# A change to a kernel

A Trainium2 kernel in raw Bass. Each change is traced through the code before it is run; then its result is given, and at the end why.

## The inputs

From the reference program:

~~~python
D_MODEL = 1024
BATCH = 1
SEQ = 1024
DEPTH = 1
DEC_BATCH = 8
DEC_SEQ = 8
PAST_LEN = 1024
PAGE_SIZE = 128
N_META = 16
HEAD_DIM = 64
N_HEADS_A = 8
N_HEADS_B = 8
N_IDX_HEADS = 8
IDX_DIM = 64
TOP_K_MAX = 256
Q_BLOCK = 128
ROPE_THETA = 10000.0
D_FF = 2816
CONV_W = 3
RMS_EPS = 1e-6
WIDTH_A = N_HEADS_A * HEAD_DIM
WIDTH_B = N_HEADS_B * HEAD_DIM
SPLIT_SIZES = (WIDTH_A, WIDTH_A, WIDTH_A, N_IDX_HEADS * IDX_DIM, IDX_DIM, N_IDX_HEADS,
               WIDTH_B, WIDTH_B, WIDTH_B, D_MODEL, D_MODEL)
IN_WIDTH = sum(SPLIT_SIZES)
kernel_name = 'hybrid_dsa_stickbreaking_convffn_step'
_drawn_inputs = setup_inputs
def setup_inputs(seed: int = 0) -> dict:
    key = jax.random.key(seed)
    ks = jax.random.split(key, 24)
    n_pages = PAST_LEN // PAGE_SIZE
    n_phys = (DEC_BATCH * n_pages * 5) // 4
    nrm = lambda k, shape, scale: jax.random.normal(k, shape, jnp.float32) * scale
    page_table = jax.random.permutation(ks[8], n_phys)[:DEC_BATCH * n_pages]
    page_table = page_table.reshape(DEC_BATCH, n_pages).astype(jnp.int32)
    return {
        'x_prompt': nrm(ks[0], (BATCH, SEQ, D_MODEL), 1.0),
        'x_sample': nrm(ks[1], (DEC_BATCH, DEC_SEQ, D_MODEL), 1.0),
        'cache_k_a': nrm(ks[2], (DEPTH, n_phys, PAGE_SIZE, N_HEADS_A, HEAD_DIM), 1.0),
        'cache_v_a': nrm(ks[3], (DEPTH, n_phys, PAGE_SIZE, N_HEADS_A, HEAD_DIM), 1.0),
        'cache_k_idx': nrm(ks[4], (DEPTH, n_phys, PAGE_SIZE, IDX_DIM), 1.0),
        'cache_k_b': nrm(ks[5], (DEPTH, n_phys, PAGE_SIZE, N_HEADS_B, HEAD_DIM), 1.0),
        'cache_v_b': nrm(ks[6], (DEPTH, n_phys, PAGE_SIZE, N_HEADS_B, HEAD_DIM), 1.0),
        'state_conv': nrm(ks[7], (DEPTH, DEC_BATCH, CONV_W - 1, D_FF), 1.0),
        'page_table': page_table,
        'meta_tokens': nrm(ks[9], (N_META, D_MODEL), 1.0),
        'g_attn': 1.0 + nrm(ks[10], (DEPTH, D_MODEL), 0.02),
        'w_in': nrm(ks[11], (DEPTH, D_MODEL, IN_WIDTH), D_MODEL ** -0.5),
        'w_branch_a': nrm(ks[12], (DEPTH, WIDTH_A, D_MODEL), WIDTH_A ** -0.5),
        'w_branch_b': nrm(ks[13], (DEPTH, WIDTH_B, D_MODEL), WIDTH_B ** -0.5),
        'w_o': nrm(ks[14], (DEPTH, D_MODEL, D_MODEL), D_MODEL ** -0.5),
        'g_ffn': 1.0 + nrm(ks[15], (DEPTH, D_MODEL), 0.02),
        'w_up': nrm(ks[16], (DEPTH, D_MODEL, 2 * D_FF), D_MODEL ** -0.5),
        'conv_w': nrm(ks[17], (DEPTH, CONV_W, D_FF), CONV_W ** -0.5),
        'conv_b': nrm(ks[18], (DEPTH, D_FF), 0.02),
        'w_down': nrm(ks[19], (DEPTH, D_FF, D_MODEL), D_FF ** -0.5),
        'g_final': 1.0 + nrm(ks[20], (D_MODEL,), 0.02),
    }
def setup_inputs(seed=0):
    import zlib
    import numpy as np
    out = dict(_drawn_inputs(seed))
    spreads = {}
    factors = {'g_attn': 2.88, 'g_ffn': 2.851, 'conv_b': 5.402, 'g_final': 2.923}
    for name, (base, spread) in spreads.items():
        noise = np.random.default_rng([zlib.crc32(name.encode()), seed]).standard_normal(out[name].shape)
        drawn = base * np.exp(spread * noise) if base else spread * noise
        out[name] = jnp.asarray(drawn.astype(out[name].dtype))
    for name, factor in factors.items():
        out[name] = (out[name] * factor).astype(out[name].dtype)
    return out
~~~

## The kernel

This version passes the check below. Parts that the changes do not touch are left out, as marked.

~~~python
from contextlib import ExitStack, contextmanager
import numpy as np
import concourse.bass as bass
import concourse.mybir as mybir
F32 = mybir.dt.float32
F32R = mybir.dt.float32r
BF16 = mybir.dt.bfloat16
I32 = mybir.dt.int32
ALU = mybir.AluOpType
ACT = mybir.ActivationFunctionType
AX = mybir.AxisListType
P = 128
D = 1024
# ... lines 14 to 17 left out
NB, NQ = 8, 8
PAST = 1024
PAGE = 128
PAGES = PAST // PAGE
HEADS = 8
HD = 64
PAIRS = HEADS // 2
# ... lines 25 to 30 left out
ROWS = NT * P
# ... lines 32 to 35 left out
SK = PAST + NQ
HQ = HEADS * NQ
# ... lines 38 to 45 left out
    def __init__(self, sem, n=0):
        self.sem, self.n = sem, n
# ... lines 48 to 63 left out
def norm_project(nc, ctx, load_rows, x_ring, square, gain, sums, gamma, ident, ident_in, hi, lo, constants, constants_in, w_in,
                 cos, sin, w_raw, raw_in, proj, behind, index_loads):
    def sb(name, shape, dt=F32):
        return ctx.enter_context(nc.sbuf_tensor(f"np_{name}", shape, dt, align_bytes=64))
    def sem(name):
        return nc.alloc_semaphore(f"np_{name}")
    XR, RING, OUTS, SQUARED_FIRST, ROTARY_LAG = 5, 4, 6, 5, 3
# ... lines 71 to 86 left out
    rows_in = [sem(f"rows_in{t}") for t in range(NT)]
    stored = [sem(f"stored{b}") for b in range(OUTS)]
    gain_in, squared, newton, rooted, normed, tables_in = (sem(n) for n in ("gain_in", "squared", "newton", "rooted", "normed",
                                                                            "tables_in"))
    turns, hi_out, lo_out, hi_made, lo_made, products, multiplied, evacuated = (
        sem(n) for n in ("turns", "hi_out", "lo_out", "hi_made", "lo_made", "products", "multiplied", "evacuated"))
# ... lines 93 to 289 left out
def projections(nc, ctx, tag, w_in, cos, sin, hi, lo, w_raw, raw_in, done, first, proj, head, plain_pairs, behind, selection, load_ahead, load_between=None):
    def sb(name, shape, dt=F32):
        return ctx.enter_context(nc.sbuf_tensor(f"{tag}_{name}", shape, dt, align_bytes=64))
    def sem(name):
        return nc.alloc_semaphore(f"{tag}_{name}")
# ... lines 295 to 308 left out
    stored = [sem(f"stored{s}") for s in range(RING)]
# ... lines 310 to 441 left out
        def _(pe):
            def body(k, two, following):
                for s in range(2):
                    width = two[s][1]
                    wait_split(pe, k, s)
                    for t in range(NT):
                        v = NT * s + t
                        if not (is_first(k) and v < RING):
                            pe.wait_ge(evacuated[v % RING], 3 * k + v // RING)
                        at = slice(t * P, (t + 1) * P)
                        out = acc[v % RING][:, 0:width]
                        for c in range(KC):
                            pe.matmul(out, hi[:, c, at], w_hi[s][:, c, 0:width], start=c == 0, stop=False)
                            pe.matmul(out, hi[:, c, at], w_lo[s][:, c, 0:width], start=False, stop=False)
                            ins = pe.matmul(out, lo[:, c, at], w_hi[s][:, c, 0:width], start=False, stop=c == KC - 1)
                        ins.then_inc(products, 1)
            pairs(pe, body)
class Steps:
    def __init__(self, sem, per, unit=1):
        self.sem, self.per, self.unit = sem, per, unit
# ... lines 462 to 470 left out
    for (steps, _, _), value in zip(waits, values):
# ... lines 472 to 474 left out
class IndexLoads:
    UNITS = NB // 2
    ALL_IN = 16 * 2 * PAGES
    ROWS_IN = 16 * (HEADS + 1)
    WEIGHTS_IN = 16 * 2 * HEADS
    def __init__(self, nc, ctx, pages, cache, proj):
        self.nc, self.pages, self.cache, self.sample_rows = nc, pages, cache, proj[S_ROW:ROWS, :]
        self.new_keys = ctx.enter_context(nc.sbuf_tensor("si_new_keys", [NQ, NB, HD], F32))
        self.q_rows = ctx.enter_context(nc.sbuf_tensor("si_q_rows", [HQ, NB, HD], F32))
        self.w_rows = ctx.enter_context(nc.sbuf_tensor("si_w_rows", [P, self.UNITS], F32))
        self.rows_in, self.weights_in = (nc.alloc_semaphore(f"si_{n}") for n in ("rows_in", "weights_in"))
# ... lines 486 to 512 left out
class PromptRows:
    def __init__(self, nc, ctx, proj):
        def sb(name, shape):
            return ctx.enter_context(nc.sbuf_tensor(f"pi_{name}", shape, F32, align_bytes=64))
        self.tiled = proj.rearrange("(t p) n -> p t n", p=P)
        self.q, self.k, self.w = sb("q_rows", [P, NT, P]), sb("k_rows", [P, NT, 2, HD]), sb("w_in_rows", [P, NT, HEADS])
        self.keys_in, self.weights_in, self.rows_in, self.zeroed = (nc.alloc_semaphore(f"pi_{n}") for n in (
# ... lines 520 to 527 left out
def sample_index(nc, ctx, loads, rows, sel16, later, ident, scores_out, scores):
    def sb(name, shape, dt=F32):
        return ctx.enter_context(nc.sbuf_tensor(f"si_{name}", shape, dt, align_bytes=64))
    def sem(name):
        return nc.alloc_semaphore(f"si_{name}")
    CH = chunks(SK, SK // 3)
    NC, NU = len(CH), loads.UNITS
    new_keys, q_rows, w_rows = loads.new_keys, loads.q_rows, loads.w_rows
    keys_t = [sb(f"keys_t{b}", [P, SK]) for b in range(2)]
    q_t = [sb(f"q_t{b}", [P, HQ]) for b in range(2)]
# ... lines 538 to 543 left out
    rows_in, weights_in, padded, stored = loads.rows_in, loads.weights_in, sem("padded"), sem("stored")
    weights_set, turns, turned_out, dotted, relued, summed, sums_out = (
        sem(x) for x in ("weights_set", "turns", "turned_out", "dotted", "relued", "summed", "sums_out"))
# ... lines 547 to 550 left out
        def _(sp):
            rows.load(sp)
            sp.wait_ge(padded, NU)
            for u in range(NU):
                sp.wait_ge(sums_out, NC * (u + 1))
                sp.dma_start(scores_out[2 * NQ * u:2 * NQ * (u + 1), :], total[u][:]).then_inc(stored, 16)
            sp.wait_ge(stored, 16 * NU)
        @block.gpsimd
        def _(pool):
            for u in range(NU):
                pool.memset(total[u][:, SK:NP_ROWS], LEAST).then_inc(padded, 1)
            pool.memset(scores[:], 0.0).then_inc(rows.zeroed, 1)
# ... lines 563 to 630 left out
        def _(dve):
            dve.wait_ge(weights_in, loads.WEIGHTS_IN)
            for u in range(NU):
                ins = dve.tensor_scalar(weigh[u][:], sel16[:], w_rows[:, u:u + 1], HEADS ** -0.5, ALU.mult, ALU.mult)
            ins.then_inc(weights_set, 1)
            for u in range(NU):
                for c, (a, n) in enumerate(CH):
                    v = NC * u + c
                    dve.wait_ge(summed, v + 1)
                    if c < NC - 1:
                        dve.tensor_copy(total[u][:, a:a + n], sums[v % 2][:, 0:n]).then_inc(sums_out, 1)
                    else:
                        dve.tensor_copy(total[u][:, a:PAST], sums[v % 2][:, 0:PAST - a])
                        dve.tensor_tensor(total[u][:, PAST:SK], sums[v % 2][:, PAST - a:n], later[:],
                                          ALU.add).then_inc(sums_out, 1)
# ... lines 646 to 648 left out
def prompt_index(nc, ctx, rows, sample_scores, ident, scores, w_raw, raw_in, first):
    def sb(name, shape, dt=F32):
        return ctx.enter_context(nc.sbuf_tensor(f"pi_{name}", shape, dt, align_bytes=64))
    def sem(name):
        return nc.alloc_semaphore(f"pi_{name}")
# ... lines 654 to 656 left out
    NU, ND, RING, NR = len(UNITS), len(DOTS), 6, 4
    GROUPS = [(0, 4), (4, 4), (8, 1)]
    q_rows, k_rows, w_in_rows = rows.q, rows.k, rows.w
    q_t = sb("q_t", [P, ROWS])
# ... lines 661 to 665 left out
    keys_in, weights_in, rows_in = rows.keys_in, rows.weights_in, rows.rows_in
    keys_turned, keys_out, scaled, samples_in = sem("keys_turned"), sem("keys_out"), sem("scaled"), sem("samples_in")
    zeroed = rows.zeroed
    selected = sem("selected")
    turns = Steps(sem("turns"), len(GROUPS))
    q_out = Steps(sem("q_out"), len(GROUPS))
    dotted = Steps(sem("dotted"), ND)
# ... lines 673 to 676 left out
        def _(sp):
            for i in range(1, PAIRS):
                sp.wait_ge(turns.sem, turns.at(i, -1))
                rows.load_queries(sp, i)
            sp.wait_ge(zeroed, 1)
            sp.dma_start(scores[S_AT:P, SCORE_AT[NT - 1]:SCORES_W], sample_scores).then_inc(samples_in, 16)
            sp.wait_ge(samples_in, 16)
        @block.gpsimd
        def _(pool):
            pool.wait_ge(added.sem, added.at(PAIRS - 1, NU - 1))
            for t in INDEX_TILES:
                r = tile_rows(t)
                at = scores[0:r, SCORE_AT[t] + t * P:SCORE_AT[t] + t * P + r]
                ins = pool.affine_select(out=at, in_=at, compare_op=ALU.is_ge, fill=LEAST, base=0,
                                         pattern=[[-1, r]], channel_multiplier=1)
            ins.then_inc(selected, 1)
            pool.wait_ge(selected, 1)
# ... lines 694 to 743 left out
        def _(dve):
            added.credit(dve)
            dve.wait_ge(weights_in, 16)
            dve.tensor_scalar(w_rows[:], w_in_rows[:], HEADS ** -0.5, None, ALU.mult).then_inc(scaled, 1)
            first.take_low(dve, w_raw, 0)
            first.take_low(dve, w_raw, 1)
            dve.wait_ge(scaled, 1)
            dve.wait_ge(zeroed, 1)
            last = [max(c for c, d in enumerate(DOTS) if d[0] == u) for u in range(NU)]
            with dve.Fori(0, PAIRS) as i:
                for u, (t, hh) in enumerate(UNITS):
                    r, w = tile_rows(t), key_width(t)
                    dve.wait_ge(relued.sem, relued.at(i, last[u]))
                    dve.wait_ge(added.sem, added.at(i, u - 1 if hh else u + 1 - NU))
                    total = scores[0:r, SCORE_AT[t]:SCORE_AT[t] + w]
                    dve.scalar_tensor_tensor(total, relu[u % NR][0:r, 0:w], w_rows[0:r, t, bass.ds(2 * i + hh, 1)],
                                             total, ALU.mult, ALU.add).then_inc(added.sem, 1)
class FirstWeights:
    LOADED = 3
    PARTS = 2
    def __init__(self, nc, ctx):
        self.hi, self.lo = (ctx.enter_context(nc.sbuf_tensor(f"pr_w_{n}0", [P, KC, 512], F32R, side="right", align_bytes=64))
                            for n in ("hi", "lo"))
        self.high_out, self.made = nc.alloc_semaphore("pr_first_high"), nc.alloc_semaphore("pr_first_made")
# ... lines 768 to 775 left out
class Bisection:
# ... lines 777 to 780 left out
    def __init__(self, nc, ctx, scores):
        n = len(INDEX_TILES)
        self.flags = ctx.enter_context(nc.sbuf_tensor("bi_flags", [P, SCORES_W], BF16, align_bytes=64))
        def sb(name, dt=F32):
            return ctx.enter_context(nc.sbuf_tensor(f"bi_{name}", [P, n], dt))
# ... lines 786 to 839 left out
class Selection:
# ... lines 841 to 843 left out
    def __init__(self, nc, ctx, search, spare):
# ... lines 845 to 847 left out
        self.low_half, self.high_half, self.carry = (
            ctx.enter_context(nc.sbuf_tensor(f"tk_{n}", [P, len(INDEX_TILES)], I32))
# ... lines 850 to 886 left out
        ins = self.search.count_tile(dve, j, ALU.is_le)
# ... lines 888 to 920 left out
def stick(nc, ctx, proj, ident, q_rows, k_rows, qk_in, selection, sample_mask, load_ahead, out_t):
    def sb(name, shape, dt=F32):
        return ctx.enter_context(nc.sbuf_tensor(f"st_{name}", shape, dt, align_bytes=64))
    def sem(name):
        return nc.alloc_semaphore(f"st_{name}")
# ... lines 926 to 948 left out
    q_t = [sb(f"q_t{b}", [P, ROWS]) for b in range(2)]
# ... lines 950 to 962 left out
    stored = [sem(f"stored{b}") for b in range(2)]
    made, taken, scanned, weighed, turns, turns_out, used, o_out = (
        sem(x) for x in ("made", "taken", "scanned", "weighed", "turns", "turns_out", "used", "o_out"))
# ... lines 966 to 974 left out
    with nc.Block() as block:
# ... lines 976 to 999 left out
        def _(pool):
            pool.memset(forbidden[:], 0.0).then_inc(mask_made, 1)
            pool.wait_ge(mask_made, 1)
            pool.affine_select(out=forbidden[:], in_=forbidden[:], compare_op=ALU.is_gt, fill=NEG, base=0,
                               pattern=[[-1, P]], channel_multiplier=1).then_inc(mask_made, 1)
            pool.tensor_copy(spread_one[:], ident[:]).then_inc(mask_made, 1)
            selection.allow_all(pool)
            for g in range(NG):
                r, w = tile_rows(g % NT), key_width(g % NT)
                for hh in range(2):
                    pool.wait_ge(scanned, 2 * g + hh + 1)
                    x = prob[g % R][hh][0:r, 0:w - 1]
                    pool.tensor_tensor(x, x, rest[g % R][hh][0:r, 1:w], ALU.mult).then_inc(weighed, 1)
# ... lines 1013 to 1091 left out
        def _(act):
# ... lines 1093 to 1114 left out
            def take_turn(c):
                g, hh, k0, n = TURNS[c]
                r, w = tile_rows(g % NT), tile_rows(k0)
                if g >= 2 and c == turns_of[g][0]:
                    act.wait_ge(used, g - 1)
                act.wait_ge(turns, c + 1)
                act.activation(prob_t[g % 2][hh][0:w, k0:k0 + n, 0:r], turned[c % NTB][0:w, 0:n, 0:r],
                               ACT.Copy).then_inc(turns_out, 1)
            def evacuate(i, k):
                first, last = O_GROUPS[k]
                act.wait_ge(used, i * NT + last)
                if k == 0 and i >= 2:
                    act.wait_ge(stored[i % 2], 16 * (i // 2))
                w = min(last * P, NP_ROWS) - first * P
                act.activation(o_all[i % 2][:, first * P:first * P + w], o[:, 0:w], ACT.Copy).then_inc(o_out, 1)
# ... lines 1130 to 1146 left out
        def _(dve):
            dve.memset(unread[:], 1.0).then_inc(unread_set, 1)
            dve.wait_ge(unread_set, 1)
            for n in range(NG):
                r, w = tile_rows(n % NT), key_width(n % NT)
                for hh in range(2):
                    dve.wait_ge(taken, max(c for c, h2, _, _ in scores_of[n] if h2 == hh) + 1)
# ... lines 1154 to 1160 stand in the diff
        return nc.alloc_semaphore(f"sp_{name}")
    NS, NTB, R, TURN_LAG, USE_LAG = 4, 2, 3, 2, 3
    NG = PAIRS * NT
# ... lines 1164 to 1187 left out
    q_t, k_t = sb("q_t", [P, ROWS]), sb("k_t", [P, ROWS])
# ... lines 1189 to 1193 left out
    part = [sb(f"part{b}", [P, 2]) for b in range(R)]
    o_all = sb("o_all", [P, ROWS])
    banks = [ctx.enter_context(nc.psum_tensor(f"sp_banks{b}", [P, 512], F32)) for b in range(NS)]
# ... lines 1197 to 1205 stand in the diff
    def woven(n):
        beside = turns_of[n - TURN_LAG] if TURN_LAG <= n < NG + TURN_LAG else []
        if n >= NG:
# ... lines 1209 to 1211 left out
    with nc.Block() as block:
        @block.sync
        def _(sp):
            def load_qk(i):
                sp.dma_start(q_rows[:], tiled[:, :, O_QA + P * i:O_QA + P * (i + 1)]).then_inc(rows_in, 16)
                sp.dma_start(k_rows[:], tiled[:, :, O_KA + P * i:O_KA + P * (i + 1)]).then_inc(rows_in, 16)
            def store(i):
                sp.wait_ge(o_out, (i + 1) * len(O_GROUPS))
                sp.dma_start(out_t[i, :, 0:NP_ROWS], o_all[:, 0:NP_ROWS]).then_inc(stored, 16)
            def load_ahead(i):
                if i == 0:
                    sp.wait_ge(loads.numbers_in, 16)
                    numbers.extend(loads.page_numbers(sp, h) for h in range(2))
                    loads.load_rows(sp, loads.A)
                    loads.load_rows(sp, loads.B)
                    loads.load_masks(sp)
                if i < 3:
                    loads.load_keys(sp, i, numbers[i % 2])
                if i >= 1:
                    loads.load_values(sp, i - 1, numbers[(i - 1) % 2])
            numbers = []
            loads.load_numbers(sp)
            for i in range(PAIRS):
                if i >= 2:
                    sp.wait_ge(used, (i - 1) * NT)
                sp.dma_start(v_rows[i % 2][:], tiled[:, :, O_VA + P * i:O_VA + P * (i + 1)]).then_inc(v_in[i % 2], 16)
                if i + 1 < PAIRS:
                    sp.wait_ge(qk_turned, (i + 1) * len(QK))
                    load_qk(i + 1)
                if i >= 1:
# ... lines 1242 to 1248 stand in the diff
                if c >= NS:
                    what, k = in_bank[c - NS]
                    pe.wait_ge(qk_out if what == "copy" else masked, k + 1)
            def turn_qk(i, b):
                what, t0, n = QK[b]
                c = copies_of[i, b]
                if b == 0:
                    pe.wait_ge(rows_in, 32 * (i + 1))
                bank_free(c)
                for t in range(t0, t0 + n):
                    for k, rows in enumerate([q_rows, k_rows] if what == "both" else [q_rows if what == "q" else k_rows]):
                        at = (t - t0 + k) * P
                        ins = pe.transpose(banks[c % NS][:, at:at + P], rows[:, t, :], ident[:])
                ins.then_inc(qk_turned, 1)
            def score(g, k):
# ... lines 1264 to 1267 left out
                pe.wait_ge(qk_out, len(QK) * i + max([0, 2, 4][t // 4], [1, 3, 4][last_key]) + 1)
                for c, _, _, hh, a, w in two:
                    bank_free(c)
                for c, _, _, hh, a, w in two:
                    pe.matmul(banks[c % NS][:, 0:w], q_t[half(hh), t * P:(t + 1) * P], k_t[half(hh), a:a + w],
                              start=True, stop=True).then_inc(dotted, 1)
            def turn(c):
                g, hh, k0, n = TURNS[c]
                r = tile_rows(g % NT)
                pe.wait_ge(shared, 2 * g + hh + 1)
                if c >= NTB:
                    pe.wait_ge(turns_out, c - NTB + 1)
# ... lines 1280 to 1366 left out
        def _(dve):
# ... lines 1368 to 1384 left out
            def divide(g):
# ... lines 1386 to 1388 left out
                if g >= R:
                    dve.wait_ge(shared, 2 * (g - R + 1))
                dve.reciprocal(part[g % R][0:r, :], total[g % R][0:r, :]).then_inc(parted, 1)
                dve.wait_ge(parted, g + 1)
                for hh in range(2):
                    x = prob[g % R][hh][0:r, 0:w]
                    dve.tensor_scalar(x, x, part[g % R][0:r, hh:hh + 1], None, ALU.mult).then_inc(shared, 1)
            def evacuate(i, k):
                first, last = O_GROUPS[k]
                dve.wait_ge(used, i * NT + last)
                if k == 0 and i:
                    dve.wait_ge(stored, 16 * i)
                w = min(last * P, NP_ROWS) - first * P
                dve.tensor_copy(o_all[:, first * P:first * P + w], o[(i * len(O_GROUPS) + k) % 2][:, 0:w]).then_inc(o_out, 1)
# ... lines 1403 to 1411 left out
class SampleLoads:
# ... lines 1413 to 1417 left out
    ROWS_IN = 16 * (2 * 2 * HEADS + 4)
    MASKS_IN = 16 * 2 * HEADS
    def __init__(self, nc, ctx, proj, caches, pages, sample_mask):
        def sb(name, shape, dt=F32):
            return ctx.enter_context(nc.sbuf_tensor(f"sa_{name}", shape, dt, side="right", align_bytes=64))
        def sem(name):
            return nc.alloc_semaphore(f"sa_{name}")
        self.caches, self.pages, self.sample_mask = caches, pages, sample_mask
        self.sample_rows = proj[S_ROW:ROWS, :]
        self.keys = [sb(f"keys{r}", [P, PAGES, WB]) for r in range(self.RING)]
        self.values = [sb(f"values{r}", [P, PAGES, WB]) for r in range(self.RING)]
        self.page_no = sb("page_no", [1, NB * PAGES], I32)
        self.q_rows = [sb(f"q_rows{b}", [P, NB // 2, HD]) for b in range(2)]
# ... lines 1431 to 1437 stand in the diff
        sp.dma_start(self.page_no[:], self.pages).then_inc(self.numbers_in, 16)
    def load_rows(self, sp, b):
        for p in range(PAIRS):
            for s in range(2):
                for hh in range(2):
                    at, col = p * (P // PAIRS) + s * 16 + hh * NQ, self.COLS[b][0] + (2 * p + hh) * HD
                    sp.dma_start(self.q_rows[b][at:at + NQ, :, :], self.sample_rows[:, col:col + HD]
                                 .rearrange("(i s q) d -> q i s d", s=2, q=NQ)[:, :, s, :]).then_inc(self.rows_in, 16)
        sp.dma_start(self.new_keys[b][:], self.sample_rows[:, self.COLS[b][1]:self.COLS[b][1] + WB]).then_inc(self.rows_in, 16)
        sp.dma_start(self.new_values[b][0:NB * NQ, :],
                     self.sample_rows[:, self.COLS[b][2]:self.COLS[b][2] + WB]).then_inc(self.rows_in, 16)
# ... lines 1449 to 1459 left out
    def load_half(self, sp, h, numbers, to, cache, sem):
# ... lines 1461 to 1463 left out
    def load_keys(self, sp, h, numbers):
        self.load_half(sp, h, numbers, self.keys, self.caches[h // 2 % 2][0], self.keys_in)
    def load_values(self, sp, h, numbers):
        self.load_half(sp, h, numbers, self.values, self.caches[h // 2 % 2][1], self.values_in)
def sample_attn(nc, ctx, loads, own2, spread, mine, strict, forbid, ident, out_ts, all_out, stored, next_weights, next_place, next_in,
                load_next):
    def sb(name, shape, dt=F32):
        return ctx.enter_context(nc.sbuf_tensor(f"sa_{name}", shape, dt, align_bytes=64))
    def sem(name):
        return nc.alloc_semaphore(f"sa_{name}")
    A, B = 0, 1
    NU, RING, HALVES, IN_HALF = NB, loads.RING, loads.HALVES, loads.IN_HALF
    QUAD = P // PAIRS
    keys, values, q_rows, masks = loads.keys, loads.values, loads.q_rows, loads.masks
    new_keys, new_values = loads.new_keys, loads.new_values
    rows_in, masks_in, keys_in, values_in = loads.rows_in, loads.masks_in, loads.keys_in, loads.values_in
    q_t = [[sb(f"q_t{b}_{s}", [P, NB // 2, PAIRS, QUAD]) for s in range(2)] for b in range(2)]
# ... lines 1481 to 1488 stand in the diff
    own = sb("own", [P, 2, HD])
# ... lines 1490 to 1496 stand in the diff
                                               sem("log_a"))
    powered, shared, new_spread, new_turned, new_out = (sem("powered"), sem("shared"), sem("new_spread"),
                                                        sem("new_turned"), sem("new_out"))
    weighed, own_kept, summed, collected = sem("weighed"), sem("own_kept"), sem("summed"), sem("collected")
    def flat(b):
        return z[b][:].rearrange("p a n -> p (a n)")[:, 0:SK]
# ... lines 1503 to 1512 left out
    with nc.Block() as block:
        @block.sync
        def _(sp):
            page_regs = {}
            def numbers(h):
                s = 2 * (h // 4) + h % 2
                if s not in page_regs:
# ... lines 1520 to 1527 stand in the diff
            load_keys(RING)
            load_keys(RING + 1)
            for h in range(RING + 2, HALVES):
                load_keys(h)
# ... lines 1532 to 1537 stand in the diff
            load_next(sp)
            for b in range(2):
                sp.wait_ge(collected, NU - 1 + b)
# ... lines 1541 to 1557 stand in the diff
                if u:
                    pool.wait_ge(new_turned, u)
                pool.tensor_tensor(prob_new[:], prob[b][:, None, PAST:SK].to_broadcast([P, NB, NQ]),
                                   mine[:, u // 2, :, None].to_broadcast([P, NB, NQ]), ALU.mult).then_inc(new_spread, 1)
        @block.tensor
        def _(pe):
            def turn(h, j):
# ... lines 1565 to 1568 left out
                for p in range(PAIRS):
                    ins = pe.transpose(turned[g % 2][:, cols(p)], keys[h % RING][:, j, cols(p)], ident[:])
                ins.then_inc(turns[g % 2], 1)
            def score(h, c):
# ... lines 1573 to 1587 left out
                ins.then_inc(dotted, 1)
            def turn_probs(u):
                b = u % 2
                pe.wait_ge(powered, u + 1)
                for k in range(2):
                    g = prob_group(u, k)
                    pe.wait_ge(emptied[k], g // 2)
                    for j in range(4):
                        ins = pe.transpose(turned[k][:, cols(j)], prob[b][:, cols(4 * k + j)], ident[:])
                    ins.then_inc(turns[k], 1)
                pe.wait_ge(new_spread, u + 1)
                pe.transpose(z[b][0:NB * NQ, 2, P:2 * P], prob_new[:].rearrange("p s q -> p (s q)"),
                             ident[:]).then_inc(new_turned, 1)
            def weigh(u):
                b = u % 2
# ... lines 1603 to 1608 stand in the diff
                    for j in range(PAGES):
                        for p in range(PAIRS):
                            ins = pe.matmul(z[b][quad(p), 0, 0:P], prob_t[s][:, j, p, :], values[h % RING][:, j, cols(p)],
                                            start=s == 0 and j == 0, stop=False)
                    if s == 1:
                        for p in range(PAIRS):
                            ins = pe.matmul(z[b][quad(p), 0, 0:P], prob_new_t[:, quad(p)], new_values[b][:, cols(p)],
                                            start=False, stop=True)
                    ins.then_inc(weighed, 1)
            def sum_heads(u):
                b = u % 2
# ... lines 1620 to 1626 stand in the diff
                    ins = pe.transpose(turned[b][:, cols(i)], q_wide[b][:, i, :, :].rearrange("p a d -> p (a d)"), ident[:])
                ins.then_inc(turns[b], 1)
            for b in range(2):
                pe.wait_ge(emptied[b], 1)
                for p in range(PAIRS):
                    ins = pe.transpose(turned[b][:, p * NB * NQ:(p + 1) * NB * NQ], new_keys[b][:, cols(p)],
                                       ident[0:NB * NQ, 0:NB * NQ])
# ... lines 1634 to 1657 left out
        def empty_page(engine, copy, h, j):
            g, c = page_group(h, j), j // 4
            engine.wait_ge(turns[g % 2], g // 2 + 1)
            if j % 4 < 2 and h:
                engine.wait_ge(dotted, 2 * h + c - 1)
            copy(keys_t[c][:, :, cols(j % 4)], turned[g % 2][:].rearrange("p (a n) -> p a n", a=PAIRS)
                 ).then_inc(emptied[g % 2], 1)
        def empty_probs(engine, copy, u, k):
# ... lines 1666 to 1671 stand in the diff
                           turned[k][:].rearrange("p (j n) -> p j n", n=QUAD)[:, :, at])
            ins.then_inc(emptied[k], 1)
        @block.scalar
        def _(act):
# ... lines 1676 to 1682 stand in the diff
                ins = act.activation(q_t[A][s][:, :, :, at].rearrange("p i a n -> p (i a) n"),
                                     turned[0][:].rearrange("p (j n) -> p j n", n=QUAD)[:, :, at], ACT.Copy,
                                     scale=HD ** -0.5)
# ... lines 1686 to 1688 left out
            def log_b(u, n):
                k = 3 * (u // 2) + n
                if n == 0:
                    act.wait_ge(dotted, 4 * u + 4)
                    if u >= 2:
                        act.wait_ge(log_a, 2 * (u // 2))
                    act.activation(least[:], flat(B), ACT.Abs).then_inc(logged, 1)
                    return
                act.wait_ge(logged, k)
                if n == 1:
                    act.activation(least[:], least[:], ACT.Exp, scale=-1.0).then_inc(logged, 1)
                else:
                    act.activation(least[:], least[:], ACT.Ln, bias=1.0).then_inc(logged, 1)
            def power(u):
                if u % 2 == A:
                    act.wait_ge(masked, u + 2)
                    act.activation(prob[A][:], prob[A][:], ACT.Exp, bias=low[:], accum_out=total[:]).then_inc(powered, 1)
                else:
                    act.wait_ge(log_a, 2 * (u // 2) + 2)
                    act.activation(prob[B][:], prob[B][:], ACT.Exp).then_inc(powered, 1)
            def take_new(u):
                act.wait_ge(new_turned, u + 1)
                copy(prob_new_t[0:NB * NQ, :], z[u % 2][0:NB * NQ, 2, P:2 * P]).then_inc(new_out, 1)
# ... lines 1712 to 1749 left out
        @block.vector
        def _(dve):
# ... lines 1752 to 1760 stand in the diff
                ins = dve.tensor_scalar(q_t[B][s][:, :, :, at].rearrange("p i a n -> p (i a) n"),
                                        turned[1][:].rearrange("p (j n) -> p j n", n=QUAD)[:, :, at],
                                        HD ** -0.5, None, ALU.mult)
# ... lines 1764 to 1769 stand in the diff
                if u >= 2:
                    dve.wait_ge(new_turned, u - 1)
                dve.tensor_tensor_reduce(prob[A][:], flat(A), masks[:, u // 2, :], 1.0, LEAST, ALU.add, ALU.max,
                                         top[:]).then_inc(masked, 1)
                dve.wait_ge(masked, u + 1)
                dve.tensor_scalar(low[:], top[:], -1.0, None, ALU.mult).then_inc(masked, 1)
            def soften(u):
                n = 3 * (u // 2)
                dve.wait_ge(logged, n + 3)
                dve.scalar_tensor_tensor(soft[:], flat(B), 0.0, least[:], ALU.max, ALU.add).then_inc(softened, 1)
                dve.wait_ge(softened, n + 1)
                dve.tensor_tensor(soft[:, PAST:SK], soft[:, PAST:SK], strict[:], ALU.mult).then_inc(softened, 1)
# ... lines 1782 to 1786 left out
            def subtract(u):
# ... lines 1788 to 1791 left out
                dve.tensor_tensor(prob[B][:], flat(B), least[:], ALU.subtract).then_inc(log_a, 1)
                dve.wait_ge(log_a, 2 * (u // 2) + 1)
                dve.tensor_tensor(prob[B][:, PAST:SK], prob[B][:, PAST:SK], forbid[:], ALU.add).then_inc(log_a, 1)
            def keep_own(u):
# ... lines 1796 to 1800 left out
                if u % 2 == A:
                    dve.wait_ge(powered, u + 1)
                    dve.reciprocal(part[:], total[:]).then_inc(shared, 1)
                    dve.wait_ge(shared, u // 2 + 1)
# ... lines 1805 to 1846 left out
def merge(nc, ctx, proj, out_ts, o_in, samples_stored, w_in, hi, lo, x_all, ident, w_o, w_o_in):
    def sb(name, shape, dt=F32):
        return ctx.enter_context(nc.sbuf_tensor(f"me_{name}", shape, dt, align_bytes=64))
    def sem(name):
        return nc.alloc_semaphore(f"me_{name}")
# ... lines 1852 to 1861 left out
    turns, hi_out, lo_out = sem("turns"), sem("hi_out"), sem("lo_out")
# ... lines 1863 to 1866 left out
        def _(sp):
            def load_gates(t):
                sp.dma_start(gates[t % 2][:].rearrange("p a n -> p (a n)"),
                             proj[t * P:(t + 1) * P, O_GA:O_GA + 2 * D]).then_inc(gates_in[t % 2], 16)
            load_gates(0)
            load_gates(1)
            for t in range(1, NT):
                sp.wait_ge(w_lo_made, t)
                if t == NT - 1:
                    sp.wait_ge(cleared, 1)
                load_merge_rows(sp, out_ts, x_all, t, o_in, samples_stored)
            for t in range(2, NT):
                sp.wait_ge(turns, t - 1)
                load_gates(t)
                for c in range(t - 2, t - 1 if t < NT - 1 else KC):
                    sp.wait_ge(o_lo_made, c + 2)
                    sp.dma_start(x_all[:, c, :], w_o[c * P:(c + 1) * P, :]).then_inc(w_o_in[c], 16)
        @block.gpsimd
        def _(pool):
            pool.wait_ge(w_lo_made, NT - 1)
            pool.memset(o_raw(NT - 1)[:, :, TAIL:S_AT], 0.0).then_inc(cleared, 1)
# ... lines 1888 to 1970 left out
def output_norm(nc, ctx, load_rows, w_in, gamma, ident, hi, lo, x_all, load_up, up_raw, up_in, up_hi, up_lo, up_hi_made, up_lo_made):
    def sb(name, shape, dt=F32):
        return ctx.enter_context(nc.sbuf_tensor(f"wo_{name}", shape, dt, align_bytes=64))
    def sem(name):
        return nc.alloc_semaphore(f"wo_{name}")
# ... lines 1976 to 1985 left out
    newton, rooted, normed, turns, hi_out, lo_out = (sem("newton"), sem("rooted"), sem("normed"), sem("turns"),
                                                     sem("hi_out"), sem("lo_out"))
# ... lines 1988 to 1993 left out
        def _(sp):
            sp.dma_start(gain[:], gamma.to_broadcast([P, D])).then_inc(gain_in, 16)
            sp.dma_start(x_all[:, NT - 1, :], load_rows[NT - 1]).then_inc(x_in[NT - 1], 16)
            for t in range(KC):
                sp.wait_ge(lo_made, t + 1)
                sp.dma_start(x_all[:, t, :], load_rows[t]).then_inc(x_in[t], 16)
            load_up(sp, 0)
# ... lines 2001 to 2092 left out
def ffn(nc, ctx, up_raw, up_in, up_hi0, up_lo0, up_hi_made, up_lo_made, load_up, w_down, conv_w, conv_b, state, hi, lo, x_all, sums, conv_out):
    def sb(name, shape, dt=F32):
        return ctx.enter_context(nc.sbuf_tensor(f"ff_{name}", shape, dt, align_bytes=64))
    def sem(name):
        return nc.alloc_semaphore(f"ff_{name}")
# ... lines 2098 to 2100 left out
    ND = 2 * NT
# ... lines 2102 to 2137 left out
        def _(sp):
            with nc.allow_non_contiguous_dma(reason="the small weights, once"):
                sp.dma_start(w_sb[:], conv_w).then_inc(small_in, 16)
                sp.dma_start(bias_sb[:], conv_b).then_inc(small_in, 16)
                sp.dma_start(state_sb[:], state).then_inc(small_in, 16)
            def load_down(k):
                sp.dma_start(down_raw[:], w_down[bass.ds(k * P, P), :]).then_inc(down_in, 16)
            def body(k, parity, first, last):
                if not last:
                    sp.wait_ge(up_lo_made, k + 1)
                    load_up(sp, k + 1)
                if not first:
                    sp.wait_ge(down_lo_made, k)
                load_down(k)
            steps(sp, body)
            sp.wait_ge(conv_steps, CONV * NF)
            sp.dma_start(conv_out, ends[:]).then_inc(ends_out, 16)
            sp.wait_ge(ends_out, 16)
        @block.gpsimd
        def _(pool):
            pool.memset(a_ext[:, 0:2], 0.0)
            pool.memset(g[:, NP_ROWS:S_ROW], 0.0).then_inc(cleared, 1)
# ... lines 2160 to 2306 left out
def norm_out(nc, ctx, x_all, sums, gain, y):
    def sb(name, shape, dt=F32):
        return ctx.enter_context(nc.sbuf_tensor(f"no_{name}", shape, dt, align_bytes=64))
    def sem(name):
        return nc.alloc_semaphore(f"no_{name}")
# ... lines 2312 to 2314 left out
    gain_in, newton, rooted, made, stored = (sem("gain_in"), sem("newton"), sem("rooted"), sem("made"),
                                             sem("stored"))
    with nc.Block() as block:
        @block.sync
        def _(sp):
            sp.dma_start(gain_sb[:], gain.to_broadcast([P, D])).then_inc(gain_in, 16)
            for t in range(NT):
                sp.wait_ge(made, t + 1)
                sp.dma_start(y[t], out[t][:]).then_inc(stored, 16)
            sp.wait_ge(stored, 16 * NT)
        @block.scalar
        def _(act):
            act.wait_ge(newton, 1)
            act.activation(root[:], var[:], ACT.Sqrt).then_inc(rooted, 1)
        @block.vector
        def _(dve):
            dve.tensor_scalar(var[:], sums[:], 1.0 / D, EPS, ALU.mult, ALU.add).then_inc(newton, 1)
            dve.wait_ge(rooted, 1)
            dve.reciprocal(r0[:], root[:]).then_inc(newton, 1)
            dve.wait_ge(newton, 2)
            dve.tensor_tensor(r1[:], r0[:], r0[:], ALU.mult).then_inc(newton, 1)
            dve.wait_ge(newton, 3)
            dve.scalar_tensor_tensor(root[:], r1[:], -0.5, var[:], ALU.mult, ALU.mult).then_inc(newton, 1)
            dve.wait_ge(newton, 4)
            dve.scalar_tensor_tensor(rstd[:], root[:], 1.5, r0[:], ALU.add, ALU.mult).then_inc(newton, 1)
            dve.wait_ge(newton, 5)
            dve.wait_ge(gain_in, 16)
            for t in range(NT):
                dve.scalar_tensor_tensor(out[t][:], x_all[:, t, :], rstd[:, t:t + 1], gain_sb[:], ALU.mult,
                                         ALU.mult).then_inc(made, 1)
CONSTANTS = ("ident", "sel16", "later", "own2", "spread", "mine", "strict", "forbid")
def program(nc, a, y, proj, conv_out):
    internal = lambda name, shape, dt=F32: nc.dram_tensor(name, shape, dt, kind="Internal").ap()
    sample_scores = internal("sample_scores", [NB * NQ, NP_ROWS])
    sample_mask = internal("sample_mask", [NB * NQ, SK], BF16)
    out_ts = tuple(internal(f"out_t_{b}", [PAIRS, P, ROWS]) for b in "ab")
    with ExitStack() as whole:
# ... lines 2352 to 2357 left out
        def split_rows(ctx, name):
            return tuple(ctx.enter_context(nc.sbuf_tensor(f"{name}_{k}", [P, KC, ROWS], F32R, align_bytes=64)) for k in ("hi", "lo"))
# ... lines 2360 to 2365 left out
        selection = Selection(nc, mask_scope, search, behind_weights[:, 2 * ROWS:])
        stick_in, sparse_in = nc.alloc_semaphore("stick_in"), nc.alloc_semaphore("sparse_in")
# ... lines 2368 to 2371 left out
        with nc.cleanup_on_exit():
            with ExitStack() as scope:
# ... lines 2374 to 2376 left out
                with ExitStack() as key_scope:
# ... lines 2378 to 2389 left out
                    with ExitStack() as ctx:
                        prompt_index(nc, ctx, prompt_rows, sample_scores, c["ident"], scores,
                                     w_raw, raw_in, first)
                with ExitStack() as ctx:
                    search.semaphores(nc)
                    projections(nc, ctx, "pr", a["w_in"], a["cos"], a["sin"], hi, lo, w_raw, raw_in, 2, first, proj,
                                HEAD_PAIRS, PLAIN_PAIRS, None, selection, load_stick)
        sparse_rows = [mask_scope.enter_context(nc.sbuf_tensor(f"sp_{n}_rows", [P, NT, P], F32, align_bytes=64)) for n in "qk"]
        selection.place_first(nc, mask_scope)
        def load_sparse(sp):
            sp.dma_start(sparse_rows[0][:], tiled[:, :, O_QA:O_QA + P]).then_inc(sparse_in, 16)
            sp.dma_start(sparse_rows[1][:], tiled[:, :, O_KA:O_KA + P]).then_inc(sparse_in, 16)
        with score_scope, ExitStack() as ctx:
            stick(nc, ctx, proj, c["ident"], *stick_rows, stick_in, selection, sample_mask, load_sparse, out_ts[1])
# ... lines 2404 to 2410 stand in the diff
                w_in = [nc.alloc_semaphore(f"branch_w_in{k}") for k in range(2 * PAIRS)]
                w_o_in = [nc.alloc_semaphore(f"w_o_in{k}") for k in range(KC)]
                all_out = [scope.enter_context(nc.sbuf_tensor(f"all_out{b}", [P, PAIRS, NB * NQ], F32)) for b in range(2)]
                samples_stored = nc.alloc_semaphore("samples_stored")
                o_in = [nc.alloc_semaphore(f"me_o_in{t}") for t in range(NT)]
                def load_first_rows(sp):
                    load_merge_rows(sp, out_ts, x_all, 0, o_in, samples_stored)
                with load_scope, ExitStack() as ctx:
                    sample_attn(nc, ctx, loads, c["own2"], c["spread"], c["mine"], c["strict"], c["forbid"], c["ident"],
                                out_ts, all_out, samples_stored, (a["w_branch_a"], a["w_branch_b"]), x_all, w_in, load_first_rows)
                with ExitStack() as wide:
                    hi, lo = split_rows(wide, "m")
                    with ExitStack() as ctx:
                        merge(nc, ctx, proj, out_ts, o_in, samples_stored, w_in, hi, lo, x_all, c["ident"], a["w_o"], w_o_in)
# ... lines 2425 to 2451 left out
def kernel(**inputs):
# ... lines 2453 to 2460 left out
    before = np.arange(NQ)[None] < query[:, None]
# ... lines 2462 to 2492 left out
    y, proj, ends = r["out_y"].reshape(ROWS, D), r["out_proj"], r["out_conv_out"]
# ... lines 2494 to 2504 left out
~~~

## The check

Each version is built for the chip and then run in the instruction-level simulator with its race detector on. The run must end, and the outputs must be finite and agree with the reference within bounds. A version can fail by a data race, a semaphore race, a deadlock, NaN or inf, wrong values, a read of memory that it has not written, or a refusal by the build. The simulator fills memory that was never written with NaN and refuses most reads of bytes that still belong to an earlier tile.

## Change 1, to the kernel above

~~~diff
--- before.py
+++ after.py
@@ -1154,7 +1154,7 @@
                     x = rest[n % R][hh][0:r, 0:w]
                     dve.tensor_tensor_scan(x[:, ::-1], x[:, ::-1], unread[0:r, :].to_broadcast([r, w]), 1.0,
                                            ALU.mult, ALU.bypass).then_inc(scanned, 1)
-def sparse(nc, ctx, proj, ident, q_rows, k_rows, rows_in, selection, out_t, loads):
+def sparse(nc, ctx, proj, ident, own2, q_rows, k_rows, rows_in, selection, out_t, loads):
     def sb(name, shape, dt=F32):
         return ctx.enter_context(nc.sbuf_tensor(f"sp_{name}", shape, dt, align_bytes=64))
     def sem(name):
@@ -1197,9 +1197,10 @@
     turned = [ctx.enter_context(nc.psum_tensor(f"sp_turned{b}", [P, 4, P], F32)) for b in range(NTB)]
     o = [ctx.enter_context(nc.psum_tensor(f"sp_o{b}", [P, 4 * P], F32)) for b in range(2)]
     v_in = [sem(f"v_in{b}") for b in range(2)]
-    qk_turned, qk_out, dotted, masked, lowest, powered, parted, shared, turns, turns_out, used, o_out, stored = (
+    qk_turned, qk_out, dotted, masked, lowest, powered, parted, shared, turns, turns_out, used, o_out = (
         sem(x) for x in ("qk_turned", "qk_out", "dotted", "masked", "lowest", "powered", "parted", "shared", "turns",
-                         "turns_out", "used", "o_out", "stored"))
+                         "turns_out", "used", "o_out"))
+    stored = loads.prompt_stored
     tiled = proj.rearrange("(t p) n -> p t n", p=P)
     def half(hh):
         return slice(hh * HD, (hh + 1) * HD)
@@ -1242,7 +1243,14 @@
                     store(i - 1)
                 load_ahead(i)
             store(PAIRS - 1)
-            sp.wait_ge(stored, 16 * PAIRS)
+        @block.gpsimd
+        def _(pool):
+            pool.wait_ge(loads.rows_in, loads.ROWS_IN)
+            for b in range(2):
+                for i in range(NB // 2):
+                    ins = pool.tensor_tensor(loads.q_wide[b][:, i, :, :], loads.q_rows[b][:, i:i + 1, :].to_broadcast([P, 2, HD]),
+                                             own2[:, :, None].to_broadcast([P, 2, HD]), ALU.mult)
+                ins.then_inc(loads.widened, 1)
         @block.tensor
         def _(pe):
             def bank_free(c):
@@ -1431,7 +1439,10 @@
         self.masks = sb("masks", [P, NB // 2, SK], BF16)
         self.new_keys = [sb(f"new_keys{b}", [NB * NQ, WB]) for b in range(2)]
         self.new_values = [sb(f"new_values{b}", [P, WB]) for b in range(2)]
+        self.soft = sb("soft", [P, SK])
+        self.q_wide = [self.soft[:, b * 512:(b + 1) * 512].rearrange("p (i a d) -> p i a d", i=NB // 2, a=2) for b in range(2)]
         self.numbers_in, self.rows_in, self.masks_in = sem("numbers_in"), sem("rows_in"), sem("masks_in")
+        self.widened, self.prompt_stored = sem("widened"), sem("prompt_stored")
         self.keys_in = [sem(f"keys_in{r}") for r in range(self.RING)]
         self.values_in = [sem(f"values_in{r}") for r in range(self.RING)]
     def load_numbers(self, sp):
@@ -1481,8 +1492,8 @@
     new_keys_t = [sb(f"new_keys_t{b}", [P, PAIRS, NB * NQ]) for b in range(2)]
     keys_t = [sb(f"keys_t{c}", [P, PAIRS, 512]) for c in range(2)]
     prob = [sb(f"prob{b}", [P, SK]) for b in range(2)]
-    soft, least = sb("soft", [P, SK]), sb("least", [P, SK])
-    q_wide = [soft[:, b * 512:(b + 1) * 512].rearrange("p (i a d) -> p i a d", i=NB // 2, a=2) for b in range(2)]
+    least = sb("least", [P, SK])
+    soft, q_wide, widened, prompt_stored = loads.soft, loads.q_wide, loads.widened, loads.prompt_stored
     prob_new = sb("prob_new", [P, NB, NQ])
     prob_t = [sb(f"prob_t{s}", [P, PAGES, PAIRS, QUAD]) for s in range(2)]
     prob_new_t = sb("prob_new_t", [P, P])
@@ -1490,7 +1501,7 @@
     top, low, total, part = (sb(n, [P, 1]) for n in ("top", "low", "total", "part"))
     z = [ctx.enter_context(nc.psum_tensor(f"sa_z{b}", [P, 3, 512], F32)) for b in range(2)]
     turned = [ctx.enter_context(nc.psum_tensor(f"sa_turned{k}", [P, 512], F32)) for k in range(2)]
-    zeroed, widened = sem("zeroed"), sem("widened")
+    zeroed, q_zeroed = sem("zeroed"), sem("q_zeroed")
     turns = [sem(f"turns{k}") for k in range(2)]
     emptied = [sem(f"emptied{k}") for k in range(2)]
     dotted, masked, logged, softened, log_a = (sem("dotted"), sem("masked"), sem("logged"), sem("softened"),
@@ -1520,8 +1531,9 @@
                     page_regs[s] = loads.page_numbers(sp, h)
                 return page_regs[s]
             def load_keys(h):
+                pages = numbers(h)
                 sp.wait_ge(turns[1], page_group(h - RING, PAGES - 1) // 2 + 1)
-                loads.load_keys(sp, h, numbers(h))
+                loads.load_keys(sp, h, pages)
             def load_values(h):
                 sp.wait_ge(weighed, h - RING + 1)
                 loads.load_values(sp, h, numbers(h))
@@ -1532,6 +1544,7 @@
                 load_values(h - 2)
             load_values(HALVES - 2)
             load_values(HALVES - 1)
+            sp.wait_ge(prompt_stored, 16 * PAIRS)
             for c in range(2 * PAIRS):
                 sp.dma_start(next_place[:, c, :], next_weights[c // PAIRS][c % PAIRS * P:(c % PAIRS + 1) * P, :]
                              ).then_inc(next_in[c], 16)
@@ -1541,17 +1554,10 @@
                 sp.dma_start(out_ts[b].rearrange("a p n -> p a n")[:, :, S_ROW:ROWS], all_out[b][:]).then_inc(stored, 16)
         @block.gpsimd
         def _(pool):
+            pool.wait_ge(prompt_stored, 16 * PAIRS)
             for s in range(2):
-                for b in range(2):
-                    pool.memset(q_t[b][s][:], 0.0)
                 ins = pool.memset(prob_t[s][:], 0.0)
             ins.then_inc(zeroed, 1)
-            pool.wait_ge(rows_in, loads.ROWS_IN)
-            for b in range(2):
-                for i in range(NB // 2):
-                    ins = pool.tensor_tensor(q_wide[b][:, i, :, :], q_rows[b][:, i:i + 1, :].to_broadcast([P, 2, HD]),
-                                             own2[:, :, None].to_broadcast([P, 2, HD]), ALU.mult)
-                ins.then_inc(widened, 1)
             for u in range(NU):
                 b = u % 2
                 pool.wait_ge(powered, u + 1)
@@ -1603,6 +1609,8 @@
                 for k in range(2):
                     pe.wait_ge(emptied[k], prob_group(u, k) // 2 + 1)
                 pe.wait_ge(new_out, u + 1)
+                if u == 0:
+                    pe.wait_ge(zeroed, 2)
                 for s in range(2):
                     h = 2 * u + s
                     pe.wait_ge(values_in[h % RING], IN_HALF * (h // RING + 1))
@@ -1620,7 +1628,6 @@
                 pe.wait_ge(own_kept, u + 1)
                 pe.matmul(z[b][:, 1, 0:NB * NQ], own[:].rearrange("p a d -> p (a d)"), spread[:], start=True,
                           stop=True).then_inc(summed, 1)
-            pe.wait_ge(zeroed, 2)
             for b in range(2):
                 pe.wait_ge(widened, b + 1)
                 for i in range(NB // 2):
@@ -1666,6 +1673,8 @@
             engine.wait_ge(turns[k], prob_group(u, k) // 2 + 1)
             if u:
                 engine.wait_ge(weighed, 2 * u)
+            else:
+                engine.wait_ge(zeroed, 2)
             for s in range(2):
                 at = slice(s * QUAD // 2, (s + 1) * QUAD // 2)
                 ins = copy(prob_t[s][:, 4 * k:4 * k + 4, :, at].rearrange("p j a n -> p (j a) n"),
@@ -1676,7 +1685,7 @@
             load_exp_ln(nc, act)
             def copy(out, of):
                 return act.activation(out, of, ACT.Copy)
-            act.wait_ge(zeroed, 2)
+            act.wait_ge(q_zeroed, 1)
             act.wait_ge(turns[0], 1)
             for s in range(2):
                 at = slice(s * QUAD // 2, (s + 1) * QUAD // 2)
@@ -1752,9 +1761,10 @@
             def copy(out, of):
                 return dve.tensor_copy(out, of)
             for b in range(2):
-                dve.memset(new_values[b][NB * NQ:P, :], 0.0)
-            dve.memset(prob_new_t[NB * NQ:P, :], 0.0).then_inc(zeroed, 1)
-            dve.wait_ge(zeroed, 2)
+                for s in range(2):
+                    ins = dve.memset(q_t[b][s][:], 0.0)
+            ins.then_inc(q_zeroed, 1)
+            dve.wait_ge(q_zeroed, 1)
             dve.wait_ge(turns[1], 1)
             for s in range(2):
                 at = slice(s * QUAD // 2, (s + 1) * QUAD // 2)
@@ -1764,6 +1774,10 @@
             ins.then_inc(emptied[1], 1)
             dve.wait_ge(turns[1], 2)
             copy(new_keys_t[B][:].rearrange("p a n -> p (a n)"), turned[1][:, 0:PAIRS * NB * NQ]).then_inc(emptied[1], 1)
+            for b in range(2):
+                dve.memset(new_values[b][NB * NQ:P, :], 0.0)
+            dve.wait_ge(prompt_stored, 16 * PAIRS)
+            dve.memset(prob_new_t[NB * NQ:P, :], 0.0).then_inc(zeroed, 1)
             dve.wait_ge(masks_in, loads.MASKS_IN)
             def mask(u):
                 dve.wait_ge(dotted, 4 * u + 4)
@@ -2404,7 +2418,7 @@
         caches = (a["cache_k_a"], a["cache_v_a"]), (a["cache_k_b"], a["cache_v_b"])
         loads = SampleLoads(nc, load_scope, proj, caches, a["pages"], sample_mask)
         with mask_scope, ExitStack() as ctx:
-            sparse(nc, ctx, proj, c["ident"], *sparse_rows, sparse_in, selection, out_ts[0], loads)
+            sparse(nc, ctx, proj, c["ident"], c["own2"], *sparse_rows, sparse_in, selection, out_ts[0], loads)
         with nc.cleanup_on_exit():
             with ExitStack() as scope:
                 x_all = scope.enter_context(nc.sbuf_tensor("x_all", [P, NT, D], F32, align_bytes=64))
~~~

### Trace

1. Hunks in order.
   - `sparse` gains the argument `own2`.
   - `stored` in `sparse` becomes `loads.prompt_stored`.
   - The closing `sp.wait_ge(stored, 16 * PAIRS)` goes. A Pool body in `sparse` widens `loads.q_rows` into `loads.q_wide`.
   - `SampleLoads` gains `soft`, `q_wide`, `widened` and `prompt_stored`.
   - `sample_attn` takes those names and adds `q_zeroed`.
   - `load_keys` reads page numbers before its wait.
   - SP waits 64 on `prompt_stored` before writing `next_place`.
   - Pool waits 64, then clears only `prob_t`.
   - PE's `zeroed` wait moves into `weigh(0)`, and `empty_probs` waits on `zeroed` at u = 0.
   - ACT waits `q_zeroed`. DVE clears `q_t` first, and clears `new_values` and `prob_new_t` later.
   - The call passes `c["own2"]`.

2. Semaphore `prompt_stored`. `store(i)` runs for i = 0..3, each +16, total 64 = 16 * PAIRS. Can two stores share the count in flight? Store i waits `o_out` at (i+1)*3, and DVE's first `o_out` of pair i comes after `dve.wait_ge(stored, 16 * i)`. For i = 1 that is 16, for i = 3 it is 48. Store i is issued only after stores 0..i-1 landed. The final wait is for the full total, which the Trainium skill requires for DMA completion. No partial count can satisfy a wait.

3. Pool in `sparse`. It waits `loads.rows_in` for ROWS_IN = 16*(32+4) = 576. `load_rows` issues 4*2*2 + 2 = 18 DMAs per branch, 36 in all, 576. SP issues both in `load_ahead(0)`, after `numbers_in`, and nothing there waits for Pool. The rows are p*32 + s*16 + hh*8 for 8 rows each, so all 128 partitions of `q_rows` are written. No hang and no unwritten read.

4. Operands of the widening: `q_wide[b][:, i, :, :]` is [P,2,64], `q_rows` broadcasts [P,1,64] to [P,2,64], and `own2` broadcasts [P,2] to the same. All are SBUF on GpSimd, with no PSUM. Eight instructions write disjoint slices, the increment sits on the last of each branch, and each core works its own partitions in order, so the last completion covers the earlier ones. `widened` reaches 2. `own2` is among the constants that reach `norm_project` with `constants_in`; the wait on it is left out, but `sel16` and `later` of the same list are read earlier.

5. Does any second Pool body already stand in `sparse`? Lines 1280 to 1366 are left out, so it cannot be excluded by reading; the printed order is sync, tensor, left-out lines, vector.

6. `soft` is now one [P,1032] float32 tensor, 4128 bytes, and `q_wide` uses columns 0..1023. The name `sa_soft` is allocated once, since the old allocation is removed; likewise `sa_widened`. The tensor lives in the loads' scope, which closes with `sample_attn`. Is `soft` overwritten before PE reads `q_wide`? `soften(1)` waits `logged` 3, reached only after `dotted` 8. PE's query transposes precede its scores. Closed.

7. Space in `sparse`, in bytes. Right side, assuming a ring of 3 (`if i < 3`): keys and values 6*16384 = 98304, page_no 256, q_rows 2048, masks 8256, new_keys 4096, new_values 4096, soft 4128, total 121184. Left, with unseen parts estimated: rows 9216, flags about 10528, v_rows 9216, q_t and k_t 9216, prob about 24960, prob_t about 18432, o_all 4608, together about 86200. The sum is near 207400, plus constants and small tensors, against about 212,800 usable. That leaves a few KiB, but lines 1164 to 1187 and 1189 to 1193 are not visible, so the fit is probable rather than shown. In `sample_attn` `soft` only changes sides.

8. The dangerous part: `o_all` is freed while the last store may still read it. Which new tensors lie on it? From a common left base, `x_all` takes 36864, `all_out` 2048 (38912), `q_t` 8192 (47104), `new_keys_t` 2048 (49152), `keys_t` 16384 (65536), `prob` about 8256 (73800), `least` 4128 (about 78000), `prob_new` 256, `prob_t` 8192 (about 86500), `prob_new_t` 512. By step 7's estimate `o_all` starts near 81600 and ends near 86200, inside `prob_t`, perhaps reaching `prob_new_t`.

9. Early writers to the new tensors before any wait on the store: DVE's `q_t` memsets, ACT and DVE copies into `q_t` and `new_keys_t`, ACT copies into `keys_t`, and possibly `least`. All lie at or below about 78000, under the estimated `o_all`. `prob_t` is cleared after Pool's wait for 64. `prob_new_t[64:128]` follows DVE's wait. `x_all` follows SP's wait. `prob_new` is written by Pool after its wait. `low` and `top` come after DVE's wait in its own queue. `own` is written after `weigh(0)`, itself behind `zeroed` 2. The gates match that layout; the exact addresses rest on left-out lines.

10. `out_ts[0]` in DRAM: `load_next(sp)` reads it after SP's `wait_ge(prompt_stored, 64)`. The sample stores write columns S_ROW onward, disjoint from `0:NP_ROWS`. Merge reads later still. No race.

11. `zeroed`: one from Pool, one from DVE, total 2. PE's `weigh(0)` reads `prob_t`, `prob_new_t` and `new_values`, after `pe.wait_ge(zeroed, 2)`. `empty_probs(…, 0, k)` waits 2 for k = 0 and 1, so no memset lands after a copy. For u = 1 and 7 the `weighed` wait of 2 or 14 stands. Can ACT fill `prob_new_t[0:64]` before the store lands? `take_new(0)` needs `new_turned` 1, then `new_spread` 1, which Pool gives after its wait. Ordered.

12. PE lost its early `zeroed` wait. Which reads depended on it? The query transposes read only `q_wide` and `ident`; `pe.wait_ge(widened, b + 1)` is met from the former block, and that also carries `rows_in` for `new_keys` and `new_values[0:64]`. The scores read `q_t`, copied by ACT or DVE behind `q_zeroed` 1, then signalled by `emptied`. The increment is on DVE's fourth memset, on a strict FIFO engine that the skill describes as not starting the next op before the pipe empties unless unheld; a later memset's completion follows the earlier ones of equal size. DVE itself waits on it.

13. Hang test: DVE's 64-wait needs only DMAs already issued in the earlier block. Pool needs the same. PE's first transposes need `widened`, already 2. `turns[1]` then reaches 1 and 2 while DVE empties before its 64-wait. No cycle.

14. `load_keys`: `numbers(3)` gives s = 1, `numbers(4)` s = 2, `numbers(15)` s = 7; each set is created once as before. `page_no` was awaited by SP in the earlier block, so the earlier read is safe.

15. Weighing: every printed count closes. The riskiest access is the last store's read of `o_all` against new tensors, held by the waits for 64 ahead of `prob_t`, `prob_new_t` and `x_all`. What remains is a race if the real address differs, then a build refusal for space. The forecast is a pass.

Verdict before the run: it passes the check (chance of passing: 77 in 100).

### Result

The version passed the check. It also gave the right result on a Trainium2 chip.

## Why change 1 passed

A near version failed with a data race:

~~~text
RaceCondition: Single-core race (core 0)
WRITE(sa_prob_new_t) without proper synchronization with prior op READ(sp_o_all) that updates sa_prompt_stored to 64, but this WRITE only waited on sa_prompt_stored >= 48 since its last clear or decrement (48 increments before that are not counted). The prior op is SDMA packets on HWDGE queue of SP (qSPDynamicHW) engines 0,1,2,3,4,5,6,7,8,9,10,11,12,13,14,15 (#323 on engine 0).
[cut]
~~~

From that version to this one:

~~~diff
--- before.py
+++ after.py
@@ -1777,4 +1777,5 @@
             for b in range(2):
                 dve.memset(new_values[b][NB * NQ:P, :], 0.0)
+            dve.wait_ge(prompt_stored, 16 * PAIRS)
             dve.memset(prob_new_t[NB * NQ:P, :], 0.0).then_inc(zeroed, 1)
             dve.wait_ge(masks_in, loads.MASKS_IN)
~~~

The weakest place is the last `o_all` store. The change removes `sp.wait_ge(stored, 16 * PAIRS)` from the end of `sparse`, so the fourth store can still be reading `o_all` while `sample_attn` writes tensors placed on the same bytes.

In this version `dve.wait_ge(prompt_stored, 16 * PAIRS)` stands before `dve.memset(prob_new_t[NB * NQ:P, :], 0.0)`. Four stores of 16 give 64, so the write comes after the last read.

The near version lacks only that line. Its message names WRITE(`sa_prob_new_t`) against READ(`sp_o_all`), an update to 64 and a waiter that had reached only 48. DVE's own last wait on that semaphore in `sparse` is `dve.wait_ge(stored, 16 * i)` at i = 3, which is 48. The message gives tensors and not the instruction, but the unordered write is the DVE memset: the one added line stands directly before it in DVE's queue, and this memset is the only DVE write to `prob_new_t` in the printed code.

Pool and SP are held by their own waits for 64: Pool before `prob_t`, SP before `next_place`. ACT's copy into `prob_new_t[0:64]` follows `new_turned`, hence `new_spread`, hence Pool's wait.

The rule: a DMA's reads of its source are finished for certain at its full completion count, not at a smaller count. The Trainium skill's DMA page states the full-count rule; the message shows the overlap. The chip run of this version was right; the near version on a chip is not run.

The trace in hindsight. The forecast was right. Steps 8 and 9 decided it: the freed `o_all`, and DVE's wait ahead of `prob_new_t`.

One false number stands in step 8, "`prob` about 8256 (73800)": 65536 + 8256 is 73792, which changes nothing.

Step 8's "perhaps reaching `prob_new_t`" is settled by the near message: the two overlap. Step 7's doubt about space is settled, since the build accepted the kernel. Step 5's doubt about a second Pool body is settled only as far as the result is right.

Steps 7, 8 and 9 rested on estimated sizes and left-out lines, step 4 on an unprinted `constants_in` wait, and step 9's remark on `own` on the left-out part of `keep_own`.

To carry over. When a closing wait on a store is moved out of a block whose buffers are then freed, list every engine's first write to the tensors that may reuse those bytes, and check that each comes after the store's full count, not after the count that engine last waited for.
